# A change to a kernel

A Trainium2 kernel in raw Bass. Each change is traced through the code before it is run; then its result is given, and at the end why.

## The inputs

From the reference program:

~~~python
D_MODEL = 1024
BATCH = 1
SEQ = 512
DEPTH = 1
CTX_LEN = 256
GRID_W = 64
N_MIXERS = 3
ALPHA = (2 * DEPTH) ** 0.25
BETA = (8 * DEPTH) ** -0.25
LN_EPS = 1e-6
RMS_EPS = 1e-6
N_MOD = 6
FFN_HIDDEN = -(-8 * D_MODEL // (3 * 256)) * 256
POOL_WINDOWS = (2, 4, 8, 16)
N_POOL_GROUPS = len(POOL_WINDOWS)
POOL_GROUP_DIM = D_MODEL // N_POOL_GROUPS
HGRN_HEAD_DIM = 128
HGRN_HEADS = D_MODEL // HGRN_HEAD_DIM
HGRN_CHUNK = 64
NA_HEAD_DIM = 64
NA_HEADS = D_MODEL // NA_HEAD_DIM
NA_ROWS = 8
NA_COLS = 16
NA_QBLOCK = 16
NA_KBAND = 32
N_POOL_LAYERS = len(range(0, DEPTH, N_MIXERS))
N_HGRN_LAYERS = len(range(1, DEPTH, N_MIXERS))
N_NA_LAYERS = len(range(2, DEPTH, N_MIXERS))
DEPTH_2 = 2
N_MIXERS_2 = 2
N_MLA_LAYERS = (DEPTH_2 + 1) // N_MIXERS_2
N_HYENA_LAYERS = DEPTH_2 // N_MIXERS_2
MLA_HEADS = 8
QK_NOPE_DIM = 128
QK_ROPE_DIM = 64
V_HEAD_DIM = 128
Q_LORA_RANK = 384
KV_LORA_RANK = 256
MLA_IN_DIM = Q_LORA_RANK + KV_LORA_RANK + QK_ROPE_DIM
ROPE_THETA = 10000.0
def setup_inputs(seed=0):
    out = dict(first_inputs(seed))
    for name, value in second_inputs(seed + 1).items():
        if name != "x":
            out[name + "_2"] = value
    return out
def setup_inputs(seed=0):
    import zlib
    import numpy as np
    out = dict(_drawn_inputs(seed))
    spreads = {}
    factors = {'pool_scale': 8.0,
     'mla_g_q_2': 8.0,
     'mla_g_kv_2': 8.0,
     'hy_freq_2': 3.381,
     'ln2_g_2': 2.762,
     'hy_d_bias_2': 2.853,
     'ln2_b_2': 5.025}
    for name, (base, spread) in spreads.items():
        noise = np.random.default_rng([zlib.crc32(name.encode()), seed]).standard_normal(out[name].shape)
        drawn = base * np.exp(spread * noise) if base else spread * noise
        out[name] = __import__('jax').numpy.asarray(drawn.astype(out[name].dtype))
    for name, factor in factors.items():
        out[name] = (out[name] * factor).astype(out[name].dtype)
    return out
~~~

## The kernel

This version passes the check below. Parts that the changes do not touch are left out, as marked.

~~~python
import math
from contextlib import ExitStack
import numpy as np
import concourse.bass as bass
from concourse import mybir
F32 = mybir.dt.float32
F32R = mybir.dt.float32r
I32 = mybir.dt.int32
ACT = mybir.ActivationFunctionType
ALU = mybir.AluOpType
AX_X = mybir.AxisListType.X
P = 128
T = 512
D = 1024
KD = D // P
FF = 2816
KF = FF // P
# ... lines 18 to 20 left out
KQ, KKV = RQ // P, RKV // P
# ... lines 22 to 24 left out
ALPHA_1 = 2.0 ** 0.25
ALPHA_2 = 4.0 ** 0.25
EPS_1, EPS_2, EPS_RMS = 1e-6, 1e-5, 1e-6
# ... lines 28 to 49 left out
FIRST_CHUNK = {}
_at = 0
for _name, _n in STREAM:
    FIRST_CHUNK[_name] = _at
    _at += _n
N_CHUNKS = _at
FFNS = (("up_1", "down_1", None), ("up_2", "down_2", "conv0"), ("up_3", "down_3", "conv1"))
class Signals:
    def __init__(self, new):
        self.w_landed = [new("w_landed_even"), new("w_landed_odd")]
        self.w_hi = new("w_hi")
        self.w_lo = new("w_lo")
        self.w_used = new("w_used")
        self.params_in = new("params_in")
# ... lines 64 to 74 left out
        self.dve_self = new("dve_self")
# ... lines 76 to 82 stand in the diff
        self.sin_arg = new("sin_arg")
# ... lines 84 to 88 left out
        self.taps = new("taps")
        self.decayed = new("decayed")
        self.flt_hi = new("flt_hi")
        self.flt_lo = new("flt_lo")
        self.spectrum = new("spectrum")
        self.odd_copied = new("odd_copied")
# ... lines 95 to 98 left out
        self.diff = new("diff")
# ... lines 100 to 104 left out
        self.x_ready = new("x_ready")
        self.x_sum = new("x_sum")
        self.ln_mean = new("ln_mean")
        self.ln_centred = new("ln_centred")
        self.ln_square = new("ln_square")
        self.sq_added = new("sq_added")
        self.y_sum = new("y_sum")
        self.ln_shift = new("ln_shift")
        self.ln_turned = new("ln_turned")
        self.ln_stat = new("ln_stat")
        self.ln_power = new("ln_power")
        self.ln_rstd = new("ln_rstd")
        self.ln_scaled = new("ln_scaled")
        self.ln_hi = new("ln_hi")
        self.ln_lo = new("ln_lo")
        self.ln_scaled_x = new("ln_scaled_x")
        self.ln_keep = new("ln_keep")
# ... lines 122 to 159 left out
        self.turned = new("turned")
# ... lines 161 to 177 left out
        self.odd_part = new("odd_part")
# ... lines 179 to 191 left out
class Place:
    def __init__(self, nc, at):
        self.nc, self.at = nc, at
    def __call__(self, name, shape, dt=F32):
        t = self.nc.alloc_sbuf_tensor_at(name, shape, dt, offset=self.at)
        self.at += -(-4 * math.prod(shape[1:]) // 64) * 64
        return t
class Buffers:
    def __init__(self, nc, ctx):
        self.ps = ctx.enter_context(nc.psum_tensor("ps", [P, 8, 512], F32))
        low = -(-nc.sbuf_base // 64) * 64
        sb = Place(nc, low)
        self.X = sb("x_residual", [P, KD, T])
        self.AH = sb("act_hi", [P, KD, T], F32R)
        self.AL = sb("act_lo", [P, KD, T], F32R)
        self.WR = sb("w_raw", [P, 2, CHUNK])
        self.WH = sb("w_hi", [P, 2, CHUNK], F32R)
        self.WL = sb("w_lo", [P, 2, CHUNK], F32R)
        self.w_slots = [(self.WH[:, i, :], self.WL[:, i, :]) for i in range(2)]
        self.PV = sb("params", [P, N_PARAMS])
        self.MOD = sb("mod_x", [P, 48])
        self.AFF = sb("affine", [P, 7, 2, KD])
        self.ident = sb("identity", [P, P])
        self.mean_w = sb("mean_weights", [P, P])
        self.lead_w = sb("lead_weights", [P, P])
        self.ones = sb("ones", [P, 1])
        self.stat = sb("stat", [P, 4, 4])
# ... lines 219 to 221 left out
        sb = Place(nc, norm_at)
        self.sq = sb("n_squares", [P, 4, T])
        self.sq_sum = sb("n_sum_of_squares", [P, T])
        self.val = sb("n_values", [P, KD, T])
        stage_at = sb.at
        sb = Place(nc, stage_at)
# ... lines 228 to 233 left out
        sb = Place(nc, stage_at + 14 * 4 * T)
        for e in range(2):
            self.w_slots.append(tuple(sb(f"w_{part}_extra{e}", [P, CHUNK], F32R)[:, :] for part in ("hi", "lo")))
        sb = Place(nc, norm_at)
# ... lines 238 to 240 left out
        sb = Place(nc, stage_at)
        self.MW = sb("mod_ring", [P, 3, D])
        self.c_row = sb("silu_c_row", [P, D])
        self.fw1 = sb("fw1", [HY_EMB, HY_W])
        self.fws = sb("fw23_bias_freq", [HY_W, 2 * HY_W + 4])
        self.fsd = sb("fw_out_sum_diff", [P, 2, 2, D])
        self.decay = sb("decay", [P, 4, T])
        self.flt = sb("filter_taps", [P, 4, T])
# ... lines 249 to 261 stand in the diff
        self.fwo = self.val[0:HY_W, :, :].rearrange("p (o d h) t -> p o d (h t)", o=2, d=2)
        self.tabr = self.WR[:, :, :].rearrange("p s (b m) -> p (s b) m", m=P)
        self.tabh, self.tabl = (t[:, 4:8, :].rearrange("p k (b m) -> p (k b) m", m=P) for t in (self.AH, self.AL))
        sb = Place(nc, norm_at)
        self.QH = sb("q_hi", [P, 6, T], F32R)
        self.QL = sb("q_lo", [P, 6, T], F32R)
        sb.at = max(sb.at, stage_at)
# ... lines 269 to 290 left out
        sb = Place(nc, heads_at)
# ... lines 292 to 294 left out
        sb = Place(nc, norm_at)
# ... lines 296 to 298 left out
        sb.at = max(sb.at, stage_at)
# ... lines 300 to 305 left out
        sb = Place(nc, y_at)
# ... lines 307 to 321 left out
        at, n = PARAMS[name]
        assert k < n
        return self.PV[:, at + k:at + k + 1]
    def par_all(self, name):
        at, n = PARAMS[name]
        return self.PV[:, at:at + n]
    def mod(self, i):
        return self.MOD[:, 8 * i:8 * i + 8]
    def norms(self):
        AFF, par_all = self.AFF, self.par_all
        return (
# ... lines 333 to 335 left out
            (EPS_2, (par_all("f_g0"), par_all("f_b0")), (ALPHA_2, AFF[:, 5, 1, :])),
            (EPS_2, (par_all("a_g1"), par_all("a_b1")), (ALPHA_2, AFF[:, 6, 1, :])),
# ... lines 338 to 346 stand in the diff
BAND_KIND = (0, 1, 1, 2)
TAP_ORDER = (2, 3, 0, 1)
# ... lines 349 to 356 stand in the diff
def unit_parts(v):
# ... lines 358 to 361 left out
    slots, last, at = [], [0, 0], 0
# ... lines 363 to 375 left out
def mod_place(t):
    ring = sum(t >= first for first in MOD_RINGS[1:])
    uses, slot = divmod(t - MOD_RINGS[ring], MOD_SLOTS[ring])
    return ring, slot, uses
# ... lines 380 to 382 left out
    def mark(self, instruction):
        instruction.then_inc(self.sem, 1)
        self.n += 1
        return self.n
def tensor_program(PE, B, S):
    ps, AH, AL = B.ps, B.AH, B.AL
    def mm3(o, lh, ll, rh, rl, start, stop, **kw):
        PE.matmul(o, lh, rh, start=start, stop=False, **kw)
        PE.matmul(o, lh, rl, start=False, stop=False, **kw)
        return PE.matmul(o, ll, rh, start=False, stop=stop, **kw)
    def chunk(c):
        PE.wait_ge(S.w_lo, c + 1)
        return [part.rearrange("p (b m) -> p b m", m=P) for part in B.weights(c)]
    def linear(c, bank, rh, rl):
        wh, wl = chunk(c)
# ... lines 398 to 416 stand in the diff
            PE.wait_ge(S.ln_lo, 8 * i + k + 1)
            for m, (wh, wl) in enumerate(blocks):
                ins = mm3(ps[:, m, :], wh[:, k, :], wl[:, k, :], AH[:, k, :], AL[:, k, :], k == 0, k == KD - 1)
                if k == KD - 1:
                    ins.then_inc(S.w_used, 1)
    def taps(v):
        n, order, kind = unit_parts(v)
        for at, q in enumerate(TAP_ORDER):
            if v:
                PE.wait_ge(S.decayed, 4 * v - 3 + at)
            PE.matmul(ps[:, q, :], B.hidn[:, q * P:(q + 1) * P], B.fsd[:, kind, order, n * 512:(n + 1) * 512],
                      start=True, stop=True).then_inc(S.taps, 1)
    def transform(v, group):
        f, parity = DFT_GROUPS[group]
        kind = v % 2
        bank = 5 if parity else 4 + 2 * f
        if group == 0:
            PE.wait_ge(S.bfly, 4 * v) if v else None
        if group == 3:
            PE.wait_ge(S.odd_copied, 2 * v + 1)
        for k in range(2):
            b = dft_block(kind, parity, k, f)
            q = 2 * parity + k
            PE.wait_ge(S.flt_lo, 4 * v + TAP_ORDER.index(q) + 1)
# ... lines 441 to 446 stand in the diff
        for k in range(KD):
            if k == 1:
                PE.wait_ge(S.odd_copied, 4)
# ... lines 450 to 456 left out
    def pool_linear(cc, v):
        wh, wl = chunk(cc)
        for m in range(4):
# ... lines 460 to 472 left out
            if m == 3:
                ins.then_inc(S.w_used, 1)
# ... lines 475 to 493 stand in the diff
        PE.wait_ge(S.consts_made, 6)
        for layer in range(2):
            PE.wait_ge(S.hid, layer + 1)
            PE.matmul(ps[0:HY_W, 0, :], B.fws[:, layer * HY_W:(layer + 1) * HY_W], B.hidn[0:HY_W, :],
                      start=True, stop=True).then_inc(S.mlp, 1)
        PE.wait_ge(S.hid, 3)
# ... lines 500 to 537 stand in the diff
        PE.wait_ge(S.x_sum, i)
        PE.matmul(ps[:, 6, :], B.lead_w[:, :], B.x_sum[:, :], start=True, stop=True).then_inc(S.ln_mean, 1)
    def keep_busy(c, n):
        high, _ = B.weights(c)
        for _ in range(n):
            PE.matmul(ps[:, 2, :], high[:, 0:P], high[:, 0:T], start=True, stop=True)
    def norm(i):
        follows = AFTER_NORM[i]
        if follows is not None:
            c = FIRST_CHUNK[follows]
            chunk(c)
            PE.wait_ge(S.x_ready, 8 * i + 3)
            keep_busy(c, 6)
# ... lines 551 to 561 stand in the diff
        for m in range(first, KD):
            wh, wl = chunk(FIRST_CHUNK[name] + m)
            if m in (4, 5):
                PE.wait_ge(S.x_ready, 8 * i + m - 3)
# ... lines 566 to 570 left out
            ins.then_inc(S.w_used, 1)
    def ffn(f, i):
# ... lines 573 to 593 stand in the diff
                    PE.wait_ge(S.hidden, j - 1)
                else:
                    PE.wait_ge(S.cv_done, 44 * layer + 2 * (j - 2) + 2)
            linear(base + 2 * j + 1, 2 * u + 1, AH, AL)
        base = FIRST_CHUNK[down]
        after = i + 1
# ... lines 600 to 617 left out
        base = FIRST_CHUNK["mla_in"]
# ... lines 619 to 642 left out
        base = FIRST_CHUNK["mla_heads"]
# ... lines 644 to 751 left out
        base = FIRST_CHUNK["hy_in"]
# ... lines 753 to 853 left out
        base = FIRST_CHUNK["hy_out"]
        blocks = [chunk(base), chunk(base + 1)]
        for low in (0, 4):
# ... lines 857 to 883 left out
def scalar_program(SC, B, S):
    ps, X, AH = B.ps, B.X, B.AH
    def w_hi(c):
        if c >= N_CHUNKS:
            return
        if WEIGHT_SLOTS[c][1]:
            SC.wait_ge(S.w_used, WEIGHT_SLOTS[c][1])
        SC.wait_ge(S.w_landed[c % 2], 16 * (c // 2 + 1))
        SC.activation(B.weights(c)[0], B.WR[:, c % 2, :], ACT.Copy).then_inc(S.w_hi, 1)
    def start():
# ... lines 894 to 902 left out
        for layer in range(3):
# ... lines 904 to 910 left out
        def filter_hi(v):
            for at, q in enumerate(TAP_ORDER):
                SC.wait_ge(S.decayed, 4 * v + at + 1)
                if v:
                    SC.wait_ge(S.spectrum, 4 * v - (1 if q < 2 else 0))
                SC.activation(B.flh[:, q, :], B.flt[:, q, :], ACT.Copy).then_inc(S.flt_hi, 1)
        def odd_part(v, f):
            SC.wait_ge(S.spectrum, 4 * v + (1, 4)[f])
            if v:
                SC.wait_ge(S.bfly, 4 * v)
            SC.activation(B.odd[:, f, :], ps[:, 5, :], ACT.Copy).then_inc(S.odd_copied, 1)
        def diff_whole(k):
            SC.wait_ge(S.diff, k + 1)
            SC.activation(B.hx[:, k, :], B.hx[:, k, :], ACT.Identity,
                          bias=B.MOD[:, k:k + 1]).then_inc(S.diff_whole, 1)
        def diff_hi(k):
            SC.wait_ge(S.diff_whole, k + 1)
# ... lines 928 to 934 stand in the diff
                SC.wait_ge(S.affine, 1)
                SC.wait_ge(S.fw_sums, 2)
                for k in range(KD):
                    SC.activation(B.hx[:, k, :], X[:, k, :], ACT.Identity, bias=B.MOD[:, k:k + 1],
                                  scale=B.AFF[:, 0, 0, k:k + 1]).then_inc(S.pool_in, 1)
# ... lines 940 to 947 left out
            if v == 2:
                for k in range(4, KD):
# ... lines 950 to 1005 stand in the diff
        base = FIRST_CHUNK[up]
        def first(j):
            c, u = base + 2 * j, j % 2
            SC.wait_ge(S.w_used, c + 1)
            if conv is None:
                if j >= 2:
                    SC.wait_ge(S.hidden, j - 1)
                SC.activation(B.CG[:, u, :], ps[:, 2 * u, :], ACT.Silu).then_inc(S.gate, 1)
            else:
                if j >= 2:
                    SC.wait_ge(S.hidden, KF * f + j - 1)
                SC.activation(B.CA[:, u, :], ps[:, 2 * u, :], ACT.Copy,
                              scale=B.par(conv, 3 * j + 1)).then_inc(S.cv_mid, 1)
        def second(j):
            c, u = base + 2 * j + 1, j % 2
            if conv is None:
                return
            SC.wait_ge(S.w_used, c + 1)
            SC.activation(B.CG[:, u, :], ps[:, 2 * u + 1, :], ACT.Copy,
# ... lines 1025 to 1043 stand in the diff
            first(j)
        second(KF - 1)
        base = FIRST_CHUNK[down]
# ... lines 1047 to 1055 left out
    def out_linear(name, i, first=0):
        base = FIRST_CHUNK[name]
# ... lines 1058 to 1064 left out
        base = FIRST_CHUNK["mla_in"]
# ... lines 1066 to 1091 left out
        base = FIRST_CHUNK["mla_heads"]
# ... lines 1093 to 1151 left out
    def hyena():
        base = FIRST_CHUNK["hy_in"]
        def mid(m):
# ... lines 1155 to 1157 left out
            SC.activation(B.U[:, m, :], ps[:, branch_bank(m), :], ACT.Copy,
                          scale=B.par("hy_short", 3 * m + 1)).then_inc(S.branch_mid, 1)
        def split_and_mid(low, high):
            for m in range(low, high):
                if m < 2:
                    w_hi(base + m + 4)
                elif m >= 4:
                    w_hi(base + m + 2)
                mid(m)
# ... lines 1167 to 1173 stand in the diff
            for q in (2 * part, 2 * part + 1):
# ... lines 1175 to 1249 left out
        for m in range(8):
# ... lines 1251 to 1257 stand in the diff
    norm(2)
# ... lines 1259 to 1265 left out
def gpsimd_program(GP, B, S):
    own = Chain(S.pool_self)
    def w_lo(c):
        GP.wait_ge(S.w_hi, c + 1)
        high, low = B.weights(c)
        GP.tensor_tensor(low, B.WR[:, c % 2, :], f32(high),
                         ALU.subtract).then_inc(S.w_lo, 1)
    def w_los(name, skip=0):
        n = dict(STREAM)[name]
        for c in range(FIRST_CHUNK[name] + skip, FIRST_CHUNK[name] + n):
            w_lo(c)
    def power(row):
        return GP.tensor_tensor(B.stat[:, row + 1, :], B.stat[:, row, :], B.minus_half[:, :], ALU.pow)
    def start():
# ... lines 1280 to 1282 left out
        def filter_lo(v):
            for at, q in enumerate(TAP_ORDER):
                GP.wait_ge(S.flt_hi, 4 * v + at + 1)
                GP.tensor_tensor(B.fll[:, q, :], B.flt[:, q, :], f32(B.flh[:, q, :]),
                                 ALU.subtract).then_inc(S.flt_lo, 1)
        def pool_lo(cc):
            for a in range(4):
                k = 4 * cc + a
# ... lines 1291 to 1297 stand in the diff
                pool_lo(0)
# ... lines 1299 to 1310 stand in the diff
        power(0).then_inc(S.ln_power, 1)
        if late:
            w_lo(FIRST_CHUNK[AFTER_NORM[i]] + 2)
# ... lines 1314 to 1320 stand in the diff
            w_lo(follows)
    def attention():
        base = FIRST_CHUNK["mla_in"]
# ... lines 1324 to 1334 left out
        base = FIRST_CHUNK["hy_in"]
# ... lines 1336 to 1396 left out
def vector_program(VE, B, S):
    ps, X, AH, AL = B.ps, B.X, B.AH, B.AL
    own = Chain(S.dve_self)
    def after(t):
        VE.wait_ge(S.dve_self, t)
    def reduced(arg, turns):
        after(own.mark(VE.tensor_scalar(turns, arg, INV_2PI, ROUND, ALU.mult, ALU.add)))
        after(own.mark(VE.tensor_scalar(turns, turns, ROUND, None, ALU.subtract)))
        for part in (PI2_A, PI2_B, PI2_C):
# ... lines 1406 to 1411 stand in the diff
        VE.memset(B.mean_w[:, :], 1.0 / D).then_inc(S.consts_made, 1)
        VE.memset(B.lead_w[:, :], 1.0 / (LEAD * P)).then_inc(S.consts_made, 1)
# ... lines 1414 to 1455 stand in the diff
            arg = B.flt[0:HY_W, 0, :]
            at = 2 * HY_W
# ... lines 1458 to 1463 stand in the diff
                VE.tensor_tensor(B.fsd[0:HY_W, layer, :, :], B.fwo[:, :, 0], B.fwo[:, :, 1],
                                 (ALU.add, ALU.subtract)[layer]).then_inc(S.fw_sums, 1)
            VE.wait_ge(S.silu_c, 1)
            mod_tiles(*((0, 1), (1, 3), (3, 6))[layer])
        def decays(v):
            VE.wait_ge(S.decay_in[v // 4], 16)
            for at, q in enumerate(TAP_ORDER):
                VE.wait_ge(S.taps, 4 * v + at + 1)
                if v:
                    VE.wait_ge(S.flt_lo, 4 * v - 3 + at)
                else:
                    VE.wait_ge(S.hid, 3)
                VE.tensor_tensor(B.flt[:, q, :], ps[:, q, :], B.decay[:, q, :], ALU.mult).then_inc(S.decayed, 1)
        def butterfly(v):
            kind = v % 2
            for f in range(2):
                VE.wait_ge(S.odd_copied, 2 * v + f + 1)
                VE.wait_ge(S.spectrum, 4 * v + (2, 3)[f])
                if v >= 2:
                    VE.wait_ge(S.spec_out[kind], 32 * (v // 2))
                VE.tensor_tensor(B.kspec[:, f, 2 * kind, :], ps[:, 4 + 2 * f, :], B.odd[:, f, :],
                                 ALU.add).then_inc(S.bfly, 1)
                VE.tensor_tensor(B.kspec[:, f, 2 * kind + 1, :], ps[:, 4 + 2 * f, :], B.odd[:, f, :],
# ... lines 1487 to 1493 stand in the diff
            decays(v + 1)
            mod_tiles(middle, high)
# ... lines 1496 to 1503 left out
            elif v in (2, 3):
                cc = v - 2
                for m in range(4 * cc, 4 * cc + 4):
                    if m % 4 == 3:
                        VE.wait_ge(S.w_used, cc + 1)
                    else:
                        VE.wait_ge(S.pool_done, 3 * cc + m % 4 + 1)
# ... lines 1511 to 1523 stand in the diff
        var, d2, sums = B.stat[:, 0, :], B.stat[:, 1, :], B.stat[:, 2:4, :].rearrange("p a b -> p (a b)")
# ... lines 1525 to 1527 left out
        if i:
# ... lines 1529 to 1533 left out
            VE.scalar_tensor_tensor(out=var, in0=B.stat[:, 2, :], scalar=eps, in1=d2, op0=ALU.add,
                                    op1=ALU.subtract).then_inc(S.ln_stat, 1)
            for k in range(1, 5):
                marks[k] = shifted(k)
# ... lines 1538 to 1544 stand in the diff
            VE.scalar_tensor_tensor(out=AL[:, k, :], in0=B.val[:, k, :], scalar=bias[:, k:k + 1],
                                    in1=f32(AH[:, k, :]), op0=ALU.add, op1=ALU.subtract).then_inc(S.ln_lo, 1)
# ... lines 1547 to 1564 left out
    def gather(i, done, banks, factor=None):
        def add(m):
            VE.wait_ge(*done(m))
            return VE.scalar_tensor_tensor(out=X[:, m, :], in0=ps[:, banks[m], :],
                                           scalar=1.0 if factor is None else factor[:, m:m + 1], in1=X[:, m, :],
                                           op0=ALU.mult, op1=ALU.add).then_inc(S.x_ready, 1)
# ... lines 1571 to 1577 stand in the diff
        for m in range(LEAD):
            add(m)
# ... lines 1580 to 1609 left out
        after(own.mark(VE.scalar_tensor_tensor(out=dst[:, 1:T], in0=ps[:, bank, 0:T - 1], scalar=B.par(name, k),
                                               in1=dst[:, 1:T], op0=ALU.mult, op1=ALU.add)))
        return VE.scalar_tensor_tensor(out=dst[:, 0:T - 1], in0=ps[:, bank, 1:T], scalar=B.par(name, k + 2),
                                       in1=dst[:, 0:T - 1], op0=ALU.mult, op1=ALU.add)
    def ffn(f, i):
        up, down, conv = FFNS[f]
        layer = f - 1
        base = FIRST_CHUNK[up]
        def first(j):
            if conv is None:
                return
            VE.wait_ge(S.cv_mid, 44 * layer + 2 * j + 1)
            conv_taps(B.CA[:, j % 2, :], 2 * (j % 2), conv, 3 * j).then_inc(S.cv_done, 1)
# ... lines 1623 to 1640 left out
        first(0)
# ... lines 1642 to 1647 stand in the diff
        gather(i, lambda m: (S.w_used, FIRST_CHUNK[name] + m + 1), OUT_BANKS)
# ... lines 1649 to 1656 left out
        after(own.mark(VE.scalar_tensor_tensor(out=B.turns, in0=angle, scalar=-1.0, in1=angle,
                                               op0=ALU.mult, op1=ALU.max)))
# ... lines 1659 to 1912 left out
def sync_program(SP, B, S, a, out):
    def fetch(c):
        if c >= 2:
            SP.wait_ge(S.w_lo, c - 1)
        SP.dma_start(B.WR[:, c % 2, :], a["w_stream"][c]).then_inc(S.w_landed[c % 2], 16)
    def fetches(low, high):
        for c in range(low, high):
            fetch(c)
    def modulation(low, high):
        for t in range(low, min(high, 48)):
            ring, slot, uses = mod_place(t)
            if uses:
                SP.wait_ge(S.mod_used, t + 1 - MOD_SLOTS[ring])
            elif ring == 1:
                SP.wait_ge(S.mod_used, (10, 15, 16)[slot])
            elif ring == 2 and slot < 3:
# ... lines 1929 to 1934 stand in the diff
        for f in range(2):
            SP.wait_ge(S.bfly, 4 * v + 2 * f + 2)
            SP.dma_start(a["spectra"][order, n, f, :, 2 * kind:2 * kind + 2, :],
                         B.kspec[:, f, 2 * kind:2 * kind + 2, :]).then_inc(S.spec_out[kind], 16)
# ... lines 1939 to 1946 stand in the diff
    SP.dma_start(B.x_tok[:, :, :], a["x_tokens"]).then_inc(S.x_tok_in, 16)
    modulation(17, 19)
    SP.wait_ge(S.dft_lo, 1)
# ... lines 1950 to 1965 stand in the diff
    SP.dma_start(B.posi, a["positions"].broadcast_to([P, T])).then_inc(S.rope_in, 16)
    base_h = FIRST_CHUNK["hy_in"]
# ... lines 1968 to 2014 left out
        S = Signals(lambda name: ctx.enter_context(nc.semaphore("s_" + name)))
        B = Buffers(nc, ctx)
        B.a = a
# ... lines 2018 to 2065 left out
def columns(v):
    return np.asarray(v).reshape(-1, P).T
# ... lines 2068 to 2071 left out
    blocks = w.reshape(KF, P, KD, P).transpose(2, 0, 1, 3).reshape(KF, KD, P, P)
# ... lines 2073 to 2110 left out
def taps(w):
    return w.reshape(3, -1, P).transpose(2, 1, 0).reshape(P, -1)
# ... lines 2113 to 2122 left out
    for layer in range(2):
# ... lines 2124 to 2156 left out
~~~

## The check

Each version is built for the chip and then run in the instruction-level simulator with its race detector on. The run must end, and the outputs must be finite and agree with the reference within bounds. A version can fail by a data race, a semaphore race, a deadlock, NaN or inf, wrong values, a read of memory that it has not written, or a refusal by the build. The simulator fills memory that was never written with NaN and refuses most reads of bytes that still belong to an earlier tile.

## Change 1, to the kernel above

~~~diff
--- before.py
+++ after.py
@@ -76,7 +76,8 @@
         self.act_self = new("act_self")
         self.pool_self = new("pool_self")
         self.silu_c = new("silu_c")
-        self.mod_in = [[new(f"mod_in{ring}_{i}") for i in range(n)] for ring, n in enumerate(MOD_SLOTS)]
+        self.mod_in = [[new(f"mod_in{ring}_{i}") for i in range(n)] for ring, n in enumerate(MOD_SLOTS[:3])]
+        self.mod_in.append(self.mod_in[0])
         self.mod_used = new("mod_used")
         self.affine = new("affine")
         self.mlp = new("mlp")
@@ -249,13 +250,17 @@
         odd_at = sb.at
         self.odd = sb("odd_spectrum", [P, 2, T])
         self.kspec = sb("filter_spectra", [P, 2, 4, T])
+        filter_at = sb.at
         self.flh = sb("filter_taps_hi", [P, 4, T], F32R)
         self.fll = sb("filter_taps_lo", [P, 4, T], F32R)
         self.x_tok = sb("x_tokens", [P, 4, D])
+        assert sb.at <= nc.sbuf_usable_end
         own, shared = [self.MW[:, i, :] for i in range(3)], [self.x_tok[:, i, :] for i in range(4)]
         turned = own[2:] + own[:2]
-        self.mod_slots = (own + shared, turned, turned + shared)
-        assert sb.at <= nc.sbuf_usable_end
+        sb = Place(nc, filter_at)
+        self.mod_late = sb("mod_ring_late", [P, 4, D])
+        late = [self.mod_late[:, i, :] for i in range(4)]
+        self.mod_slots = (own + shared, turned, turned + shared, late)
         sb = Place(nc, odd_at)
         self.zt = sb("positions_features", [HY_EMB, T])
         self.red = sb("sin_turns", [HY_W, T])
@@ -338,9 +343,10 @@
             (EPS_2, None, (par_all("f_g1"), par_all("f_b1"))),
         )
 MOD_ORDER = (1, 0, 2, 3, 4, 5)
-MOD_BATCHES = (10, 16, 22, 28, 34, 40, 45, 48, 48)
-MOD_SLOTS = (7, 3, 7)
-MOD_RINGS = (0, 16, 22, 48)
+MOD_BATCHES = (10, 16, 22, 28, 34, 40)
+MOD_LATE = 40
+MOD_SLOTS = (7, 3, 7, 4)
+MOD_RINGS = (0, 16, 22, MOD_LATE, 48)
 MOD_READS = (16, 24, 40, 48)
 BAND = P + 2 * PAD
 BAND_AT = (0, P - PAD, 2 * P - PAD, T - BAND)
@@ -349,8 +355,9 @@
 LEAD = 5
 AFTER_NORM = ("up_1", "mla_in", "up_2", "hy_in", "up_3", None)
 OUT_BANKS = (0, 1, 2, 3, 0, 1, 4, 5)
+RSTD_BANKS = (7, 3, 3, 3, 3, 3)
 POOL_BANKS = (7, 5) * 4
-EXTRA = {FIRST_CHUNK[name] + 2 + e: e for name in AFTER_NORM[1:5] for e in range(2)}
+EXTRA = {FIRST_CHUNK[name] + 2 + e: e for name in AFTER_NORM[:5] for e in range(2)}
 DFT_GROUPS = ((0, 1), (0, 0), (1, 0), (1, 1))
 def f32(ap):
     return ap.bitcast(F32)
@@ -398,19 +405,6 @@
         for k in range(KD):
             ins = mm3(ps[:, bank, :], wh[:, k, :], wl[:, k, :], rh[:, k, :], rl[:, k, :], k == 0, k == KD - 1)
         ins.then_inc(S.w_used, 1)
-    def two_behind_norm(c, i):
-        blocks = [chunk(c), chunk(c + 1)]
-        behind = 3
-        for k in range(KD + behind):
-            for bank, at in ((0, k), (1, k - behind)):
-                if 0 <= at < KD:
-                    wh, wl = blocks[bank]
-                    if bank == 0:
-                        PE.wait_ge(S.ln_lo, 8 * i + at + 1)
-                    ins = mm3(ps[:, bank, :], wh[:, at, :], wl[:, at, :], AH[:, at, :], AL[:, at, :],
-                              at == 0, at == KD - 1)
-                    if at == KD - 1:
-                        ins.then_inc(S.w_used, 1)
     def three_with_norm(c, i):
         blocks = [chunk(c + m) for m in range(3)]
         for k in range(KD):
@@ -441,6 +435,9 @@
             ins = mm3(ps[:, bank, :], B.tabh[:, b, :], B.tabl[:, b, :], B.flh[:, q, :], B.fll[:, q, :],
                       k == 0, k == 1)
         ins.then_inc(S.spectrum, 1)
+    def unit(v):
+        for group in range(4):
+            transform(v, group)
     def pool_windows():
         PE.wait_ge(S.x_tok_in, 16)
         PE.wait_ge(S.band_in, 16)
@@ -475,19 +472,12 @@
             else:
                 ins.then_inc(S.pool_done, 1)
     def first_norm_mean():
+        PE.wait_ge(S.x_ready, 7)
         for k in range(KD):
-            PE.wait_ge(S.x_ready, k + 1)
+            if k == KD - 1:
+                PE.wait_ge(S.x_ready, KD)
             ins = PE.matmul(ps[:, 7, :], B.mean_w[:, :], B.X[:, k, :], start=(k == 0), stop=(k == KD - 1))
         ins.then_inc(S.ln_mean, 1)
-    def first_norm_squares(v):
-        PE.wait_ge(S.odd_copied, 2 * v + 2)
-        for k in range(KD):
-            PE.wait_ge(S.ln_square, k + 1)
-            square = B.sq[:, k, :] if k < 4 else B.val[:, k, :]
-            for q in range(4):
-                ins = PE.matmul(ps[:, 5, q:q + 1], square[:, q * P:(q + 1) * P], B.mean_w[:, 0:1],
-                                start=(k == 0 and q == 0), stop=False, skip_group_check=True)
-        ins.then_inc(S.ln_turned, 1)
     def start():
         PE.wait_ge(S.hy_small_in, 48)
         PE.matmul(ps[0:HY_W, 0, :], B.fw1[:, :], B.zt[:, :], start=True, stop=True).then_inc(S.mlp, 1)
@@ -500,38 +490,40 @@
         PE.wait_ge(S.fw_sums, 2)
         PE.wait_ge(S.skip_in, 16)
         taps(0)
-        for v in range(8):
-            if v < 7:
-                taps(v + 1)
-            for group in range(4):
-                if group == 0:
-                    if v == 2:
-                        PE.wait_ge(S.diff, 8)
-                    elif v in (3, 4):
-                        PE.wait_ge(S.x_ready, 4 * v - 8)
-                    elif v == 6:
-                        PE.wait_ge(S.ln_stat, 1)
-                transform(v, group)
+        for v in range(4):
+            taps(v + 1)
+            if v == 2:
+                PE.wait_ge(S.diff, 8)
+            elif v == 3:
+                PE.wait_ge(S.x_ready, 4)
+            unit(v)
             if v == 1:
                 pool_windows()
             elif v in (2, 3):
                 pool_linear(v - 2, v)
-            elif v == 4:
-                first_norm_mean()
-            elif v == 5:
-                first_norm_squares(v)
-            elif v == 6:
-                PE.wait_ge(S.decayed, 32)
-                inverse_rows_of(0, 3)
+        taps(5)
+        first_norm_mean()
+        PE.wait_ge(S.x_ready, 8)
+        unit(4)
+        taps(6)
+        unit(5)
+        PE.wait_ge(S.ln_centred, 8)
+        PE.wait_ge(S.sq_added, 7)
+        columns(0, B.sq_sum, True).then_inc(S.ln_turned, 1)
+        taps(7)
+        unit(6)
+        inverse_rows_of(0)
+        unit(7)
+        PE.wait_ge(S.decayed, 32)
     def columns(slot, data, start):
         for q in range(4):
             ins = PE.matmul(ps[:, 7, 4 * slot + q:4 * slot + q + 1], data[:, q * P:(q + 1) * P], B.mean_w[:, 0:1],
                             start=(start and q == 0), stop=False, skip_group_check=True)
         return ins
-    def inverse_rows_of(i, bank):
+    def inverse_rows_of(i):
         PE.wait_ge(S.ln_power, i + 1)
         for q in range(4):
-            ins = PE.matmul(ps[:, bank, q * P:(q + 1) * P], B.stat[:, 1, q:q + 1].broadcast_to([P, P]),
+            ins = PE.matmul(ps[:, RSTD_BANKS[i], q * P:(q + 1) * P], B.stat[:, 1, q:q + 1].broadcast_to([P, P]),
                             B.ident[:, :], start=True, stop=True, skip_group_check=True)
         ins.then_inc(S.ln_rstd, 1)
     def leading_mean(i):
@@ -551,11 +543,11 @@
         PE.wait_ge(S.y_sum, i)
         PE.matmul(ps[:, 6, :], B.mean_w[:, :], B.x_sum[:, :], start=True, stop=True).then_inc(S.ln_shift, 1)
         columns(1, B.x_sum, True)
-        PE.wait_ge(S.sq_added, 7 * i)
+        PE.wait_ge(S.sq_added, 7 * i + 7)
         columns(0, B.sq_sum, False).then_inc(S.ln_turned, 1)
         if follows is not None:
             keep_busy(c, 8)
-        inverse_rows_of(i, 3)
+        inverse_rows_of(i)
         if follows is not None:
             keep_busy(c, 10)
     def out_linear(name, i, rh, rl, first=0):
@@ -573,21 +565,16 @@
         up, down, conv = FFNS[f]
         layer = f - 1
         base = FIRST_CHUNK[up]
-        if i:
-            three_with_norm(base, i)
-        else:
-            two_behind_norm(base, i)
+        three_with_norm(base, i)
         for j in range(1, KF):
             u = j % 2
             if j == 1:
                 PE.wait_ge(S.ln_scaled, 8 * i + 8)
-                if i == 0:
-                    PE.wait_ge(S.ln_scaled_x, 8)
             elif conv is None:
                 PE.wait_ge(S.gate, j - 1)
             else:
                 PE.wait_ge(S.cv_done, 44 * layer + 2 * (j - 2) + 1)
-            if not (i and j == 1):
+            if j > 1:
                 linear(base + 2 * j, 2 * u, AH, AL)
             if j >= 2:
                 if conv is None:
@@ -928,7 +915,7 @@
             if k >= 4:
                 SC.wait_ge(S.w_used, 1)
             SC.activation(AH[:, k % 4, :], B.hx[:, k, :], ACT.Copy).then_inc(S.diff_hi, 1)
-        for v in range(8):
+        for v in range(4):
             filter_hi(v)
             if v == 1:
                 SC.wait_ge(S.x_in, 16 * KD)
@@ -950,56 +937,72 @@
                     diff_whole(k)
                 for k in range(KD):
                     SC.activation(X[:, k, :], X[:, k, :], ACT.Copy, scale=ALPHA_1).then_inc(S.x_scaled, 1)
-            elif v == 5:
-                for k in range(KD):
-                    SC.wait_ge(S.ln_centred, k + 1)
-                    SC.activation(B.sq[:, k, :] if k < 4 else B.val[:, k, :], X[:, k, :],
-                                  ACT.Square).then_inc(S.ln_square, 1)
-            if v == 2:
                 for k in range(4, KD):
                     diff_hi(k)
-            elif v == 6:
-                w_hi(2)
-                w_hi(3)
+        def first_square(k):
+            SC.wait_ge(S.ln_centred, k + 1)
+            SC.activation(B.sq[:, k, :] if k < 4 else B.val[:, k, :], X[:, k, :], ACT.Square).then_inc(S.ln_square, 1)
+        def first_hi(k):
+            SC.wait_ge(S.ln_scaled, k + 1)
+            SC.activation(AH[:, k, :], B.val[:, k, :], ACT.Identity,
+                          bias=B.AFF[:, 1, 1, k:k + 1]).then_inc(S.ln_hi, 1)
+        filter_hi(4)
+        w_hi(2)
+        w_hi(3)
+        odd_part(4, 0)
+        for k in range(KD):
+            first_square(k)
+        odd_part(4, 1)
+        filter_hi(5)
+        odd_part(5, 0)
+        odd_part(5, 1)
+        filter_hi(6)
+        odd_part(6, 0)
+        SC.wait_ge(S.decayed, 32)
+        w_hi(4)
+        odd_part(6, 1)
+        filter_hi(7)
+        first_hi(0)
+        first_hi(1)
+        odd_part(7, 0)
+        first_hi(2)
+        first_hi(3)
+        odd_part(7, 1)
+        SC.wait_ge(S.flt_lo, 32)
+        w_hi(5)
+        SC.wait_ge(S.spectrum, 32)
+        for k in range(4, KD):
+            first_hi(k)
     def square(i, k):
         if k < LEAD:
             SC.wait_ge(S.ln_centred, KD + LEAD * (i - 1) + k + 1)
         else:
             SC.wait_ge(S.x_ready, 8 * i + k + 1)
         if k >= 4:
-            SC.wait_ge(S.sq_added, 7 * (i - 1) + max(k - 4, 1))
+            SC.wait_ge(S.sq_added, 7 * i + max(k - 4, 1))
         SC.activation(B.sq[:, k % 4, :], X[:, k, :], ACT.Square).then_inc(S.ln_square, 1)
     def norm(i):
         eps, to_a, keep = B.norms()[i]
-        if i:
-            square(i, 7)
-            if AFTER_NORM[i] is not None:
-                w_hi(FIRST_CHUNK[AFTER_NORM[i]] + 1)
-                w_hi(FIRST_CHUNK[AFTER_NORM[i]] + 2)
+        square(i, 7)
+        if AFTER_NORM[i] is not None:
+            w_hi(FIRST_CHUNK[AFTER_NORM[i]] + 1)
+            w_hi(FIRST_CHUNK[AFTER_NORM[i]] + 2)
         if to_a is None:
             for k in range(KD):
                 SC.wait_ge(S.ln_scaled, 8 * i + k + 1)
                 SC.activation(X[:, k, :], B.val[:, k, :], ACT.Identity,
                               bias=keep[1][:, k:k + 1]).then_inc(S.ln_keep, 1)
             return
-        own_gain = i == 0
         for k in range(KD + 1):
             if k < KD:
                 SC.wait_ge(S.ln_scaled, 8 * i + k + 1)
-                if i == 0 and k == 4:
-                    SC.wait_ge(S.spectrum, 32)
                 SC.activation(AH[:, k, :], B.val[:, k, :], ACT.Identity,
                               bias=to_a[1][:, k:k + 1]).then_inc(S.ln_hi, 1)
-            if i and k == 3:
+            if k == 3:
                 w_hi(FIRST_CHUNK[AFTER_NORM[i]] + 3)
-            if k and not own_gain:
+            if k:
                 SC.activation(X[:, k - 1, :], B.val[:, k - 1, :], ACT.Identity, scale=keep[0],
                               bias=keep[1][:, k - 1:k]).then_inc(S.ln_keep, 1)
-        if own_gain:
-            for k in range(KD):
-                SC.wait_ge(S.ln_scaled_x, k + 1)
-                SC.activation(X[:, k, :], X[:, k, :], ACT.Identity,
-                              bias=keep[1][:, k:k + 1]).then_inc(S.ln_keep, 1)
     def ffn(f):
         up, down, conv = FFNS[f]
         layer = f - 1
@@ -1025,19 +1028,20 @@
                           scale=B.par(conv, 3 * KF + 3 * j + 1)).then_inc(S.cv_mid, 1)
             SC.wait_ge(S.cv_done, 44 * layer + 2 * j + 2)
             SC.activation(B.CG[:, u, :], B.CG[:, u, :], ACT.Silu).then_inc(S.gate, 1)
-        if f:
-            w_hi(base + 4)
-            first(0)
-            w_hi(base + 5)
-            second(0)
-            first(1)
-            second(1)
-            w_hi(base + 6)
-            first(2)
-        else:
-            w_hi(base + 2)
-            first(0)
-        for j in range(3 if f else 1, KF):
+        w_hi(base + 4)
+        first(0)
+        w_hi(base + 5)
+        if f == 0:
+            for k in range(KD):
+                SC.wait_ge(S.ln_scaled_x, k + 1)
+                SC.activation(X[:, k, :], X[:, k, :], ACT.Identity,
+                              bias=B.AFF[:, 2, 1, k:k + 1]).then_inc(S.ln_keep, 1)
+        second(0)
+        first(1)
+        second(1)
+        w_hi(base + 6)
+        first(2)
+        for j in range(3, KF):
             w_hi(base + 2 * j + 1)
             second(j - 1)
             w_hi(base + 2 * j + 2)
@@ -1167,7 +1171,7 @@
         def table_hi(t):
             SC.wait_ge(S.tables_in[t], 16)
             if t == 0:
-                SC.wait_ge(S.sq_added, 21)
+                SC.wait_ge(S.sq_added, 28)
             SC.activation((B.FH, B.IH)[t][:, :, :].rearrange("p a b -> p (a b)"), B.raw_tabs[:, 1 - t, :],
                           ACT.Copy).then_inc(S.tables_hi, 1)
         def z_hi(half, part):
@@ -1251,7 +1255,6 @@
             out_hi(m)
         out_linear("hy_out", 4, 1)
     start()
-    norm(0)
     ffn(0)
     norm(1)
     attention()
@@ -1291,7 +1294,7 @@
                 GP.wait_ge(S.diff_hi, k + 1)
                 GP.tensor_tensor(B.AL[:, a, :], B.hx[:, k, :], f32(B.AH[:, a, :]),
                                  ALU.subtract).then_inc(S.diff_lo, 1)
-        for v in range(8):
+        for v in range(5):
             filter_lo(v)
             if v == 2:
                 w_lo(0)
@@ -1299,12 +1302,17 @@
                 w_lo(1)
             elif v == 3:
                 pool_lo(1)
-            elif v == 6:
-                norm(0)
-                w_lo(2)
-                w_lo(3)
+        w_lo(2)
+        w_lo(3)
+        filter_lo(5)
+        filter_lo(6)
+        GP.wait_ge(S.ln_stat, 1)
+        power(0).then_inc(S.ln_power, 1)
+        w_lo(4)
+        filter_lo(7)
+        w_lo(5)
     def norm(i):
-        late = i and AFTER_NORM[i] is not None
+        late = AFTER_NORM[i] is not None
         if late:
             w_lo(FIRST_CHUNK[AFTER_NORM[i]] + 1)
         GP.wait_ge(S.ln_stat, i + 1)
@@ -1314,7 +1322,7 @@
             w_lo(FIRST_CHUNK[AFTER_NORM[i]] + 3)
     def ffn(f):
         up, down, _ = FFNS[f]
-        w_los(up, 4 if f else 2)
+        w_los(up, 4)
         w_los(down)
         follows = FIRST_CHUNK[down] + KF
         if follows < N_CHUNKS:
@@ -1406,6 +1414,46 @@
             after(own.mark(VE.scalar_tensor_tensor(out=arg, in0=turns, scalar=-part, in1=arg,
                                                    op0=ALU.mult, op1=ALU.add)))
         return VE.tensor_scalar(arg, arg, PI_LOW, -PI_LOW, ALU.min, ALU.max)
+    AFF, par_all = B.AFF, B.par_all
+    def mod_tile(t):
+        m = 8 * MOD_ORDER[t // 8] + t % 8
+        ring, slot, uses = mod_place(t)
+        src = B.mod_slots[ring][slot]
+        if ring == 3:
+            uses += 3 if slot < MOD_RINGS[1] % MOD_SLOTS[0] else 2
+        VE.wait_ge(S.mod_in[ring][slot], 16 * (uses + 1))
+        VE.tensor_tensor_reduce(out=src, in0=src, in1=B.c_row[:, :], scale=1.0, scalar=0.0, op0=ALU.mult,
+                                op1=ALU.add, accum_out=B.MOD[:, m:m + 1]).then_inc(S.mod_used, 1)
+    def mod_read(step):
+        low, high = ((0,) + MOD_READS)[step], MOD_READS[step]
+        VE.wait_ge(S.mod_used, high)
+        VE.wait_ge(S.params_in, 16)
+        after(own.n)
+        for a in range(low // 8, high // 8):
+            g = MOD_ORDER[a]
+            own.mark(VE.tensor_tensor(B.mod(g), B.mod(g), par_all("mod_b")[:, 8 * g:8 * g + 8], ALU.add))
+        after(own.n)
+        if step == 0:
+            VE.tensor_scalar(AFF[:, 0, 0, :], B.mod(1), 1.0, None, ALU.add).then_inc(S.affine, 1)
+        elif step == 1:
+            own.mark(VE.tensor_tensor(AFF[:, 0, 1, :], B.mod(2), par_all("pool_scale"), ALU.mult))
+        elif step == 2:
+            after(own.mark(VE.tensor_scalar(AFF[:, 1, 1, :], B.mod(4), 1.0, None, ALU.add)))
+            own.mark(VE.tensor_tensor(AFF[:, 1, 0, :], par_all("ln_g0"), AFF[:, 1, 1, :], ALU.mult))
+            after(own.mark(VE.tensor_tensor(AFF[:, 1, 1, :], par_all("ln_b0"), AFF[:, 1, 1, :], ALU.mult)))
+            own.mark(VE.tensor_tensor(AFF[:, 1, 1, :], AFF[:, 1, 1, :], B.mod(3), ALU.add))
+        after(own.n)
+    def kept_rows():
+        VE.wait_ge(S.params_in, 16)
+        own.mark(VE.tensor_scalar(AFF[:, 2, 0, :], par_all("ln_g0"), ALPHA_1, None, ALU.mult))
+        for row, b, alpha in ((2, "ln_b0", ALPHA_1), (3, "ln_b1", ALPHA_2), (4, "a_b0", ALPHA_2),
+                              (5, "f_b0", ALPHA_2), (6, "a_b1", ALPHA_2)):
+            own.mark(VE.tensor_scalar(AFF[:, row, 1, :], par_all(b), alpha, None, ALU.mult))
+    def mod_tiles(low, high):
+        for t in range(low, high):
+            mod_tile(t)
+            if t + 1 in MOD_READS:
+                mod_read(MOD_READS.index(t + 1))
     def start():
         VE.memset(B.ones[:, :], 1.0).then_inc(S.consts_made, 1)
         VE.memset(B.minus_half[:, :], -0.5).then_inc(S.consts_made, 1)
@@ -1414,42 +1462,6 @@
         VE.memset(B.hidn[:, :], 0.0).then_inc(S.consts_made, 1)
         VE.wait_ge(S.consts_made, 5)
         VE.memset(B.hidn[HY_W:HY_W + 1, 0:1], 1.0).then_inc(S.consts_made, 1)
-        AFF, par_all = B.AFF, B.par_all
-        def mod_tile(t):
-            m = 8 * MOD_ORDER[t // 8] + t % 8
-            ring, slot, uses = mod_place(t)
-            src = B.mod_slots[ring][slot]
-            VE.wait_ge(S.mod_in[ring][slot], 16 * (uses + 1))
-            VE.tensor_tensor_reduce(out=src, in0=src, in1=B.c_row[:, :], scale=1.0, scalar=0.0, op0=ALU.mult,
-                                    op1=ALU.add, accum_out=B.MOD[:, m:m + 1]).then_inc(S.mod_used, 1)
-        def mod_read(step):
-            low, high = ((0,) + MOD_READS)[step], MOD_READS[step]
-            VE.wait_ge(S.mod_used, high)
-            VE.wait_ge(S.params_in, 16)
-            after(own.n)
-            for a in range(low // 8, high // 8):
-                g = MOD_ORDER[a]
-                own.mark(VE.tensor_tensor(B.mod(g), B.mod(g), par_all("mod_b")[:, 8 * g:8 * g + 8], ALU.add))
-            after(own.n)
-            if step == 0:
-                VE.tensor_scalar(AFF[:, 0, 0, :], B.mod(1), 1.0, None, ALU.add).then_inc(S.affine, 1)
-            elif step == 1:
-                own.mark(VE.tensor_tensor(AFF[:, 0, 1, :], B.mod(2), par_all("pool_scale"), ALU.mult))
-            elif step == 2:
-                own.mark(VE.tensor_scalar(AFF[:, 2, 0, :], par_all("ln_g0"), ALPHA_1, None, ALU.mult))
-                for row, b, alpha in ((2, "ln_b0", ALPHA_1), (3, "ln_b1", ALPHA_2), (4, "a_b0", ALPHA_2),
-                                      (5, "f_b0", ALPHA_2), (6, "a_b1", ALPHA_2)):
-                    own.mark(VE.tensor_scalar(AFF[:, row, 1, :], par_all(b), alpha, None, ALU.mult))
-                after(own.mark(VE.tensor_scalar(AFF[:, 1, 1, :], B.mod(4), 1.0, None, ALU.add)))
-                own.mark(VE.tensor_tensor(AFF[:, 1, 0, :], par_all("ln_g0"), AFF[:, 1, 1, :], ALU.mult))
-                after(own.mark(VE.tensor_tensor(AFF[:, 1, 1, :], par_all("ln_b0"), AFF[:, 1, 1, :], ALU.mult)))
-                own.mark(VE.tensor_tensor(AFF[:, 1, 1, :], AFF[:, 1, 1, :], B.mod(3), ALU.add))
-            after(own.n)
-        def mod_tiles(low, high):
-            for t in range(low, high):
-                mod_tile(t)
-                if t + 1 in MOD_READS:
-                    mod_read(MOD_READS.index(t + 1))
         VE.wait_ge(S.hy_small_in, 48)
         for layer in range(3):
             VE.wait_ge(S.mlp, layer + 1)
@@ -1458,6 +1470,8 @@
             after(own.mark(VE.tensor_scalar(arg, ps[0:HY_W, 0, :], B.fws[:, at + layer:at + layer + 1],
                                             B.fws[:, at + 3:at + 4], ALU.add, ALU.mult)))
             reduced(arg, B.red[:, :]).then_inc(S.sin_arg, 1)
+            if layer == 0:
+                kept_rows()
             if layer < 2:
                 VE.wait_ge(S.fw_out_in, 16)
                 VE.wait_ge(S.fsd_cleared, 1)
@@ -1487,7 +1501,7 @@
                                  ALU.subtract).then_inc(S.bfly, 1)
         decays(0)
         mod_tiles(6, MOD_BATCHES[0])
-        for v in range(7):
+        for v in range(4):
             low, high = MOD_BATCHES[v], MOD_BATCHES[v + 1]
             middle = min(low + 3, high)
             mod_tiles(low, middle)
@@ -1511,13 +1525,26 @@
                     VE.wait_ge(S.x_scaled, m + 1)
                     VE.scalar_tensor_tensor(out=X[:, m, :], in0=ps[:, POOL_BANKS[m], :], scalar=AFF[:, 0, 1, m:m + 1],
                                             in1=X[:, m, :], op0=ALU.mult, op1=ALU.add).then_inc(S.x_ready, 1)
-            elif v == 4:
-                VE.wait_ge(S.ln_mean, 1)
-                for k in range(KD):
-                    VE.tensor_tensor(X[:, k, :], X[:, k, :], ps[:, 7, :], ALU.subtract).then_inc(S.ln_centred, 1)
-            elif v == 5:
-                VE.wait_ge(S.ln_turned, 1)
-                VE.tensor_scalar(B.stat[:, 0, :], ps[:, 5, 0:4], EPS_1, None, ALU.add).then_inc(S.ln_stat, 1)
+        low, high = MOD_BATCHES[4:]
+        mod_tiles(low, low + 3)
+        decays(5)
+        mod_tiles(low + 3, high)
+        VE.wait_ge(S.ln_mean, 1)
+        for k in range(KD):
+            VE.tensor_tensor(X[:, k, :], X[:, k, :], ps[:, 7, :], ALU.subtract).then_inc(S.ln_centred, 1)
+        butterfly(4)
+        decays(6)
+        for k in range(1, KD):
+            VE.wait_ge(S.ln_square, k + 1)
+            if k > 1:
+                VE.wait_ge(S.sq_added, k - 1)
+            VE.tensor_tensor(B.sq_sum[:, :], B.sq[:, 0, :] if k == 1 else B.sq_sum[:, :],
+                             B.sq[:, k, :] if k < 4 else B.val[:, k, :], ALU.add).then_inc(S.sq_added, 1)
+        butterfly(5)
+        VE.wait_ge(S.ln_turned, 1)
+        VE.tensor_scalar(B.stat[:, 0, :], ps[:, 7, 0:4], EPS_1, None, ALU.add).then_inc(S.ln_stat, 1)
+        decays(7)
+        butterfly(6)
         norm(0, lambda: butterfly(7))
     def norm(i, amid=None):
         eps, to_a, keep = B.norms()[i]
@@ -1538,7 +1565,7 @@
         VE.wait_ge(S.ln_rstd, i + 1)
         gain, bias = to_a if to_a is not None else keep
         def scaled(k, columns, dst):
-            return VE.scalar_tensor_tensor(out=dst, in0=X[:, k, :], scalar=columns[:, k:k + 1], in1=ps[:, 3, :],
+            return VE.scalar_tensor_tensor(out=dst, in0=X[:, k, :], scalar=columns[:, k:k + 1], in1=ps[:, RSTD_BANKS[i], :],
                                            op0=ALU.mult, op1=ALU.mult)
         def low(k):
             VE.wait_ge(S.ln_hi, 8 * i + k + 1)
@@ -1571,7 +1598,7 @@
         def add_square(k):
             VE.wait_ge(S.ln_square, 8 * i + k + 1)
             if k > 1:
-                VE.wait_ge(S.sq_added, 7 * (i - 1) + k - 1)
+                VE.wait_ge(S.sq_added, 7 * i + k - 1)
             VE.tensor_tensor(B.sq_sum[:, :], B.sq[:, 0, :] if k == 1 else B.sq_sum[:, :], B.sq[:, k % 4, :],
                              ALU.add).then_inc(S.sq_added, 1)
         VE.wait_ge(S.ln_keep, 8 * i)
@@ -1642,6 +1669,8 @@
         for j in range(1, KF):
             second(j - 1)
             first(j)
+            if f == 0 and j <= 4:
+                mod_tiles(MOD_LATE + 2 * (j - 1), MOD_LATE + 2 * j)
         second(KF - 1)
         gather(i + 1, lambda m: down_tile(S, f, m), (4, 5) * 4, B.mod(5) if f == 0 else None)
     def out_linear(name, i):
@@ -1929,6 +1958,8 @@
                 SP.wait_ge(S.mod_used, 20 + slot)
             elif ring == 2:
                 SP.wait_ge(S.pooled, 8)
+            elif ring == 3:
+                SP.wait_ge(S.spectrum, 32)
             SP.dma_start(B.mod_slots[ring][slot], a["mod_t"][t]).then_inc(S.mod_in[ring][slot], 16)
     def spectrum_out(v):
         n, order, kind = unit_parts(v)
@@ -1939,8 +1970,8 @@
     for dst, name in ((B.zt, "hy_z"), (B.fw1, "hy_fw1"), (B.fws, "hy_small")):
         SP.dma_start(dst[:, :], a[name]).then_inc(S.hy_small_in, 16)
     SP.dma_start(B.c_row[:, :], a["c_row"].broadcast_to([P, D])).then_inc(S.row_in, 16)
+    SP.dma_start(B.PV[:, :], a["params"]).then_inc(S.params_in, 16)
     modulation(0, 7)
-    SP.dma_start(B.PV[:, :], a["params"]).then_inc(S.params_in, 16)
     SP.dma_start(B.ident[:, :], a["identity"]).then_inc(S.ident_in, 16)
     modulation(7, 17)
     SP.wait_ge(S.mod_used, 14)
@@ -1950,16 +1981,25 @@
     fetch(0)
     fetch(1)
     for v in range(8):
-        modulation(*((19, 19), (19, 25), (25, 34), (34, 40), (40, 46), (46, 48), (48, 48), (48, 48))[v])
+        if 1 <= v < 4:
+            modulation(*((19, 25), (25, 34), (34, 40))[v - 1])
         spectrum_out(v)
         if v == 2:
             SP.wait_ge(S.decayed, 16)
             SP.dma_start(B.decay[:, :, :], a["decay"][1]).then_inc(S.decay_in[1], 16)
-        if v == 4:
-            fetch(2)
-            fetch(3)
+        elif v == 3:
+            fetches(2, 4)
+        elif v == 5:
+            fetches(4, 6)
+        elif v == 6:
+            modulation(MOD_LATE, MOD_LATE + 4)
+            fetches(6, 8)
+    fetch(8)
+    modulation(MOD_LATE + 4, MOD_LATE + 6)
+    fetches(9, 11)
+    modulation(MOD_LATE + 6, 48)
     base = FIRST_CHUNK["mla_in"]
-    fetches(4, base + 4)
+    fetches(11, base + 4)
     SP.wait_ge(S.ln_shift, 1)
     SP.dma_start(B.swap[:, :], a["rope_swap"]).then_inc(S.rope_in, 16)
     SP.dma_start(B.rc[:, :], a["rope_consts"]).then_inc(S.rope_in, 16)
~~~

### Trace

1. The diff, hunk by hunk.
 - `mod_in` gets rings 0 to 2 plus an alias of ring 0's semaphores for ring 3.
 - Buffers: `mod_late` [P,4,D] is laid at `filter_at`, over `flh`/`fll`. The assert moves up.
 - Constants: `MOD_BATCHES` has six entries, `MOD_LATE = 40`, `MOD_SLOTS` (7,3,7,4), `RSTD_BANKS` (7,3,...), and EXTRA now includes up_1.
 - PE: `two_behind_norm` and `first_norm_squares` go, `unit` comes, the start tail is rewritten, and the `sq_added` base shifts by 7.
 - ACT: the start tail is unrolled, `norm(0)` is removed, and the X bias moves into `ffn(0)`.
 - Pool: the `w_lo` order and `power(0)` move.
 - DVE: mod helpers are hoisted, `kept_rows` is early, squares are summed on DVE, and late mod tiles run in `ffn(0)`.
 - SP: params load earlier, and fetches and late modulation are reordered.

2. Late ring semaphore counts. Ring 0 holds t=0..15 on 7 slots: slots 0 and 1 have three uses (slot 0 takes t=0,7,14), slots 2..6 have two. `MOD_RINGS[1] % MOD_SLOTS[0]` = 16 % 7 = 2, so slots 0,1 add 3 and slots 2,3 add 2. For t=40, slot 0, uses=0+3, the wait is 64, the fourth DMA. For t=42, slot 2, the wait is 48, the third. For t=44, uses=1+3, the wait is 80. The counts agree. In `modulation`, t=44 has uses=1 and waits `mod_used` at 44+1-4 = 41, so tile 40 was consumed. t=47 waits 44. Are two DMAs on one semaphore unordered? The issue of t=44 follows `mod_used` 41, which followed the wait of 64. Ring 0's own refills are ordered the same way. This closes.

3. Does `mod_late` overwrite live taps? `flh`+`fll` are 2·4·512·4 = 16384 bytes, and `mod_late` is 4·1024·4 = 16384 bytes, so it ends exactly at `fll`'s end. SP waits `spectrum` 32, after the last transform. All PE reads of `flh`/`fll` precede it. Pool reads `flh` before `flt_lo` 32, which PE awaited. Does anything in the up_1 phase live there? The extra weight slots sit at `stage_at + 14*4*T` = +28672 bytes, with 4 tiles of CHUNK·4 bytes. CHUNK holds 8 blocks of 128, 1024 columns, so 4096 bytes each and 16384 in all: +28672 to +45056.

4. What lies at that range in the start phase? From `stage_at`: MW 12288, c_row 4096 (to 16384), fw1 [HY_EMB,HY_W] of HY_W·4 bytes, fws, fsd 2·2·1024·4 = 16384, decay 8192, flt 8192. With HY_W about 64, fw1 is 256 bytes and fws (132·4=528) rounds to 576. So fsd spans 17216 to 33600, decay 33600 to 41792 and flt 41792 to 49984. The extras overlay fsd's tail, decay and flt only up to 45056. HY_W's value is in a left-out line, but any value below P changes this little. c_row at 12288..16384 remains clear for late tiles, and so do `odd`, `kspec` and `filter_at` beyond 49984.

5. Which chunk goes in the extras? EXTRA maps FIRST_CHUNK["up_1"]+2 and +3. Chunks 0 and 1 are the pool weights, so up_1 starts at 2 (`w_hi(2)`, `w_lo(2)` before) and the extras are chunks 4 and 5. `w_hi(4)` writes extra 0, the hi and lo pair at +28672..+36864: fsd's tail and decay's first 3264 bytes. ACT waits `decayed` 32 first, so decay's last read is done, and every taps matmul reading fsd precedes it. `w_hi(5)` writes the high part of extra 1, which lies at +36864..+45056: decay and the head of flt. ACT waits `flt_lo` 32 before it, which follows the last Pool read of flt, and ACT's own reads precede. These close.

6. ffn(0)'s other buffers CG, CA and hidden, from `stage_at`: lines 228 to 233 are left out. Do they cover c_row? The late tiles read `B.c_row` at 12288..16384 during ffn(0). The name `stage_at + 14 * 4 * T` means 14 tiles of [P,T] precede the extras. The previous code used this region after c_row was dead. If the CA, CG and hidden buffers together fill 14 tiles from `stage_at`, tiles 6 and 7 coincide with c_row. The layout is in left-out lines. CG and CA have 2 tiles each; conv is None for f=0, so CA is unused there, as are any conv-only tiles. The author's choice of a late ring away from MW is consistent with the stage buffers covering MW.

7. DVE wait order in the late tiles. `mod_tiles(40,42)` at j=1 follows `first(1)`. The last `mod_read(3)` runs at t+1=48, j=4, and gives MOD(5), used in gather as `B.mod(5)`. MOD_ORDER's last entry is 5, so step 3 covers 40..47 and is complete; DVE awaits `after(own.n)`. Step 2 (t=39) needs MOD(4) and MOD(3): tiles 24..39 are order 3,4. Tiles up to 40 run before the norm. Good. `kept_rows` writes rows 2..6 after `params_in` 16 and its marks are awaited by later `after(own.n)`. ACT reads `AFF[:,2,1]` after `ln_scaled_x`, later on DVE.

8. SP deadlock check. Before t=40, SP waits `spectrum` 32 after `spectrum_out(6)`. Before that, fetches(4,6) wait `w_lo` 3 and 4: chunks 2,3 come after `filter_lo(4)`. fetch 4 and 5 are then in the raw slots. Then fetches(6,8) wait `w_lo` 5 and 6. Does `w_hi(4)` on ACT need only fetch 4? Yes, issued after `spectrum_out(5)`, which waits bfly 24 from `butterfly(5)`. ACT's `w_hi(4)` sits after `odd_part(6,0)` and `decayed` 32. DVE does `butterfly(5)`, `ln_turned`, `decays(7)`. `decays(7)` waits `flt_lo` 4·7-3+at = 25..28 from `filter_lo(6)` and taps(7). PE taps(7) precedes unit(6), with no wait on it from ACT beyond `odd_part`. This closes.

9. PE stage: taps(7) waits `decayed` 25..28, issued by decays(6). `columns(0, sq_sum, True)` waits `ln_centred` 8 and `sq_added` 7. DVE adds need `ln_square` 8; ACT squares sit between `odd_part(4,0)` and `odd_part(4,1)`, and need `ln_centred`. DVE centres before `butterfly(4)`, after `ln_mean` 1. PE runs `first_norm_mean` before unit(4), needing `x_ready` 7 and 8 from v=3 on DVE. DVE decays(5) precedes, needing taps(5), which PE issued, and `flt_lo` 17..20 from `filter_lo(4)`. ACT `filter_hi(4)` waits `spectrum` 15,16 from unit(3). No cycle.

10. Bank 7 in the start. Transform f=1, even uses 4+2 = 6, f=0 uses 4, odd uses 5. Bank 7 is free but for pool banks and the mean. The mean on bank 7 starts after `x_ready` 7; the last bank-7 pool read is m=6, so it is drained. The k=7 wait covers m=7 on bank 5, and unit(4) is guarded by `x_ready` 8. `columns` into 7 follows `ln_centred` 8. `inverse_rows_of(0)` overwrites bank 7 after `ln_power` 1, which follows the `ln_stat` read.
 Is DVE `ps[:,7]` read in `scaled` done before another PE write to bank 7? norm(1)'s `columns` comes far later.

11. Bank conflict of `three_with_norm(base,0)`: it writes banks 0,1,2 from `ln_lo` 1. Bank 0..3 taps are read by decays(7), and PE waits `decayed` 32 at the end. Is `linear` m=3 on bank 3 also clear? Yes, since 32 covers every tap. PE skips j=1's first linear, already done as the third block.

12. AH/AL against the tables: `tabh`/`tabl` live in AH/AL columns 4..7, used by transforms. ACT waits `spectrum` 32 before `first_hi(4)`. DVE `low(4)` writes AL[4] after `ln_hi` 5, hence after 32. AH[0..3] held pool diffs, read before `w_used` 2, which DVE awaited for `x_ready`. `tabr` in WR: fetch(0) waited long before.
 `B.val` is overlaid by squares k≥4 and `fwo`. norm(0) scaled writes `val[k]`; squares are consumed by `sq_added` 7 on DVE itself, and DVE passed `ln_turned`, after `sq_added` 7. ACT writes `val[4..7]` after `fw_sums` long passed. The `sq` region and `x_tok` do not meet.

13. Does X scaling meet ACT's late bias? In `ffn(0)` ACT runs `first(0)` after `w_used` of chunk 2, then waits `ln_scaled_x` k+1. DVE's norm(0) writes these in order, and `butterfly(7)` runs amid it; ACT's `odd_part(7,1)` precedes in order. DVE `butterfly(7)` needs `odd_copied` 15 and 16; ACT before it needs `first_hi(2)`, `first_hi(3)`, so `ln_scaled` 4. If `amid` runs before `scaled(2)` or `scaled(3)`, ACT at `first_hi(2)` lets `odd_copied` 15 through but not 16. The place of `amid()` is in left-out lines 1547 to 1564. There `ln_rstd` is awaited first, which comes from PE before unit(7), consistent with `amid` after the scaled loop. Both `low(k)` for k≥4 need `spectrum` 32, whose group 3 needs `odd_copied` 15: ACT gives it after `first_hi(0..1)`. `ln_scaled` 4 must not wait on `low` of k≥4; it does not by index.

14. `sq_added` totals: norm(0) adds 7, so norm i reaches 7i+7. `square` waits 7i+max(k-4,1) for norm i+... : formerly 7(i-1), now 7i. `table_hi` moves 21 to 28. Every printed wait shifts by 7.

15. Weighing. No printed line shows a fault. The riskiest new accesses are the late tiles' reads of `c_row` in ffn(0), whose clearance against the stage buffers rests on unprinted places, and the late ring over the taps, closed by `SP.wait_ge(S.spectrum, 32)`. The forecast is a pass, with reserve for `c_row` and the position of `amid`.

Verdict before the run: it passes the check (chance of passing: 66 in 100).

### Result

The version passed the check. It also gave the right result on a Trainium2 chip.

## Why change 1 passed

A near version failed with a data race:

~~~text
PsumBankConflict: PSUM bank conflict (core 0): DVE READ(ps) and the earlier PE WRITE(ps) both use PSUM bank 7, partitions 0-31, and nothing orders them: the earlier instruction is PE instruction #206 and engine DVE is only synchronized with PE instructions through #193.
Prior Instruction I-1162 :  PE Matmult wait:S[s_x_ready]>=3 out=[dt.float32@ps_set+3584:[[4096, 128], [1, 512]]] in=[dt.float32@x_residual_49_set+1024:[[4096, 128], [1, 512]], dt.float32@mean_weights_59_set:[[128, 128], [1, 128]]] start_tensor_calc=False stop_tensor_calc=False tile_size=(128, 128) tile_position=(0, 0) 
[cut]
~~~

From that version to this one:

~~~diff
--- before.py
+++ after.py
@@ -473,6 +473,8 @@
                 ins.then_inc(S.pool_done, 1)
     def first_norm_mean():
+        PE.wait_ge(S.x_ready, 7)
         for k in range(KD):
-            PE.wait_ge(S.x_ready, k + 1)
+            if k == KD - 1:
+                PE.wait_ge(S.x_ready, KD)
             ins = PE.matmul(ps[:, 7, :], B.mean_w[:, :], B.X[:, k, :], start=(k == 0), stop=(k == KD - 1))
         ins.then_inc(S.ln_mean, 1)
~~~

The tightest place is bank 7. `POOL_BANKS = (7, 5) * 4` puts the pool results of m = 0, 2, 4 and 6 there. DVE reads them with `in0=ps[:, POOL_BANKS[m], :]`, m = 0 and 2 at v = 2 and m = 4 and 6 at v = 3; the last, m = 6, raises `x_ready` to 7. `first_norm_mean` then makes PE write bank 7. In the old kernel `PE.wait_ge(S.x_ready, 4 * v - 8)`, 8 at v = 4, stood before unit 4's transforms and so before the mean. Change 1 moves the mean ahead of that wait, so protection falls to `PE.wait_ge(S.x_ready, 7)`.

The near version waited only for `k + 1`. That covers the data, X[:, k, :], but not the bank. At k = 2 its wait was `x_ready` 3, exactly the message's prior matmul. The conflicting DVE read is likely m = 6; the message does not print it. DVE was synchronized with PE through #193 only, while the write was #206.

At k = 7 the wait for 8 covers X[:, 7, :], whose pool result is in bank 5. The deciding rule is in the message, and the Trainium skill's PSUM page agrees: two engines on one bank and quadrant must be ordered, because the hardware does not arbitrate. The near version on a chip: not run.

The trace in hindsight. The forecast was right. Step 10 decided it: the mean starts after `x_ready` 7 and the last bank-7 pool read is m = 6. Step 15 nevertheless ranked `c_row` and the late ring as riskiest and left this place out.

Step 5 is false in "`w_hi(4)` writes extra 0, the hi and lo pair": `w_hi` writes only `B.weights(c)[0]`, and Pool's `w_lo(4)` writes the low part after `w_hi` 5.

Step 6 rested on left-out buffer places and a guess at intent. Step 13 guessed the place of `amid`. The pass settles that neither breaks the simulator run, and the chip run gave the right result, without showing where those buffers lie.

To carry over. When a matmul group is moved ahead of a semaphore wait, check that its remaining waits cover the last read by another engine of the PSUM bank it writes, as well as the readiness of its own operands.
